# Emission timing of the deferred retention tails in the fused HGRN2 / retention / memory cross-attention layer kernel

A Trainium2 kernel in Tile, reviewed for correctness before it was run.

## The reference

~~~python
import jax, jax.numpy as jnp
from jax import lax
import numpy as np
D_MODEL = 1024
BATCH = 1
SEQ = 2048
DEPTH = 1
DEC_BATCH = 1
DEC_SEQ = 64
PAST_LEN = 1024
CHUNK = 64
SUB = 16
N_MEM = 256
EPS = 1e-6
ROPE_BASE = 10000.0
HG_H = 8
HG_DK = 128
HG_DV = 128
HG_KW = HG_H * HG_DK
HG_W = HG_H * HG_DV
RT_H = 4
RT_DK = 64
RT_DV = 128
RT_QK = RT_H * RT_DK
RT_W = RT_H * RT_DV
XA_H = 4
XA_DH = 128
XA_W = XA_H * XA_DH
D_MIX = HG_W + RT_W + XA_W
SPLIT_SIZES = (HG_KW, HG_KW, HG_W, HG_W, RT_QK, RT_QK, RT_W, RT_W, XA_W, XA_W)
D_IN = 2 * HG_KW + 2 * HG_W + 2 * RT_QK + 2 * RT_W + 2 * XA_W
kernel_name = "hgrn2_retention_memxattn_parallel_stream_step"
def _split_points():
    pts, acc = [], 0
    for s in SPLIT_SIZES[:-1]:
        acc += s
        pts.append(acc)
    return pts
def rms_norm(x, g):
    x32 = x.astype(jnp.float32)
    r = x32 * lax.rsqrt(jnp.mean(x32 * x32, axis=-1, keepdims=True) + EPS)
    return r * g.astype(jnp.float32)
def head_rms_norm(o, g):
    h, d = o.shape[-2], o.shape[-1]
    r = o * lax.rsqrt(jnp.mean(o * o, axis=-1, keepdims=True) + EPS)
    return r * g.astype(jnp.float32).reshape(h, d)
def head_group_norm(o, g):
    h, d = o.shape[-2], o.shape[-1]
    mu = jnp.mean(o, axis=-1, keepdims=True)
    c = o - mu
    r = c * lax.rsqrt(jnp.mean(c * c, axis=-1, keepdims=True) + EPS)
    return r * g.astype(jnp.float32).reshape(h, d)
def apply_rope(x, pos):
    half = x.shape[-1] // 2
    inv_freq = ROPE_BASE ** (-jnp.arange(half, dtype=jnp.float32) / half)
    ang = pos.astype(jnp.float32)[:, None] * inv_freq[None, :]
    cos, sin = jnp.cos(ang)[None, :, None, :], jnp.sin(ang)[None, :, None, :]
    x1, x2 = x[..., :half], x[..., half:]
    return jnp.concatenate([x1 * cos - x2 * sin, x1 * sin + x2 * cos], axis=-1)
def hgrn2_chunkwise(q, k, v, g, s0):
    b, t, h, dk = q.shape
    dv = v.shape[-1]
    nc, nsb = t // CHUNK, CHUNK // SUB
    def blk(a):
        return a.reshape(b, nc, nsb, SUB, h, a.shape[-1]).transpose(0, 4, 1, 2, 3, 5)
    q, k, v, g = blk(q), blk(k), blk(v), blk(g)
    gc = jnp.cumsum(g.reshape(b, h, nc, CHUNK, dk), axis=3).reshape(b, h, nc, nsb, SUB, dk)
    g_end = gc[..., -1, :]
    g_ref = jnp.concatenate([jnp.zeros_like(g_end[:, :, :, :1]), g_end[:, :, :, :-1]], axis=3)
    g_chunk = g_end[:, :, :, -1]
    q_ref = q * jnp.exp(gc - g_ref[..., None, :])
    k_ref = k * jnp.exp(g_ref[..., None, :] - gc)
    causal = jnp.tril(jnp.ones((SUB, SUB), dtype=bool))
    a_diag = jnp.where(causal, jnp.einsum('bhcaid,bhcajd->bhcaij', q_ref, k_ref), 0.0)
    o = jnp.einsum('bhcaij,bhcajv->bhcaiv', a_diag, v)
    k_end = k * jnp.exp(g_end[..., None, :] - gc)
    sb_lower = jnp.arange(nsb)[:, None] > jnp.arange(nsb)[None, :]
    mid = jnp.exp(jnp.where(sb_lower[..., None],
                            g_ref[:, :, :, :, None, :] - g_end[:, :, :, None, :, :], -jnp.inf))
    a_off = jnp.einsum('bhcaid,bhcaed,bhcejd->bhcaeij', q_ref, mid, k_end)
    o = o + jnp.einsum('bhcaeij,bhcejv->bhcaiv', a_off, v)
    k_chunk = k * jnp.exp(g_chunk[:, :, :, None, None, :] - gc)
    ds = jnp.einsum('bhcaid,bhcaiv->bhcdv', k_chunk, v)
    def step(s, inp):
        decay, d = inp
        return decay[..., None] * s + d, s
    s_fin, s_starts = lax.scan(step, s0, (jnp.moveaxis(jnp.exp(g_chunk), 2, 0), jnp.moveaxis(ds, 2, 0)))
    s_starts = jnp.moveaxis(s_starts, 0, 2)
    o = o + jnp.einsum('bhcaid,bhcdv->bhcaiv', q * jnp.exp(gc), s_starts)
    o = o.transpose(0, 2, 3, 4, 1, 5).reshape(b, t, h, dv)
    return o, s_fin
def retention_chunkwise(q, k, v, r0, chunk):
    b, t, h, dk = q.shape
    dv = v.shape[-1]
    nc = t // chunk
    log_gamma = jnp.log1p(-jnp.exp2(-5.0 - jnp.arange(h, dtype=jnp.float32)))
    pos = jnp.arange(chunk, dtype=jnp.float32)
    lg = log_gamma[:, None]
    intra = jnp.exp(lg[..., None] * jnp.abs(pos[:, None] - pos[None, :]))
    q_decay = jnp.exp(lg * (pos + 1.0))
    k_decay = jnp.exp(lg * (chunk - 1.0 - pos))
    chunk_decay = jnp.exp(log_gamma * chunk)
    qc = q.reshape(b, nc, chunk, h, dk)
    kc = k.reshape(b, nc, chunk, h, dk)
    vc = v.reshape(b, nc, chunk, h, dv)
    scores = jnp.einsum('bcihd,bcjhd->bchij', qc, kc) * intra
    o = jnp.einsum('bchij,bcjhv->bcihv', scores, vc)
    dr = jnp.einsum('bcjhd,hj,bcjhv->bchdv', kc, k_decay, vc)
    def step(r, d):
        return chunk_decay[:, None, None] * r + d, r
    r_fin, r_starts = lax.scan(step, r0, jnp.moveaxis(dr, 1, 0))
    r_starts = jnp.moveaxis(r_starts, 0, 1)
    o = o + jnp.einsum('bcihd,hi,bchdv->bcihv', qc, q_decay, r_starts)
    return o.reshape(b, t, h, dv), r_fin
def memory_kv(mem, mem_norm_g, w_mem_k, w_mem_v):
    m = rms_norm(mem, mem_norm_g)
    b = mem.shape[0]
    mk = (m @ w_mem_k.astype(jnp.float32)).reshape(b, N_MEM, XA_H, XA_DH)
    mv = (m @ w_mem_v.astype(jnp.float32)).reshape(b, N_MEM, XA_H, XA_DH)
    return mk, mv
def mixer_layer(x, pos, s_hg, s_rt, mem_k, mem_v, norm_g, w_in, lb, hg_norm_g, rt_norm_g, w_out):
    b, t, _ = x.shape
    f32 = jnp.float32
    h = rms_norm(x, norm_g)
    proj = h @ w_in.astype(f32)
    hg_q, hg_f, hg_i, hg_gate, rt_q, rt_k, rt_v, rt_gate, xa_q, xa_gate = jnp.split(proj, _split_points(), axis=-1)
    lb = lb.astype(f32)
    sig = jax.nn.sigmoid(hg_f)
    log_f = jnp.log(lb + (1.0 - lb) * sig)
    k_in = (1.0 - lb) * jax.nn.sigmoid(-hg_f)
    qa = jax.nn.silu(hg_q).reshape(b, t, HG_H, HG_DK)
    ka = k_in.reshape(b, t, HG_H, HG_DK)
    ga = log_f.reshape(b, t, HG_H, HG_DK)
    va = hg_i.reshape(b, t, HG_H, HG_DV)
    pad = (-t) % CHUNK
    pw = ((0, 0), (0, pad), (0, 0), (0, 0))
    o_hg, s_hg_new = hgrn2_chunkwise(jnp.pad(qa, pw), jnp.pad(ka, pw), jnp.pad(va, pw), jnp.pad(ga, pw),
                                     s_hg.astype(f32))
    o_hg = head_rms_norm(o_hg[:, :t], hg_norm_g).reshape(b, t, HG_W) * jax.nn.silu(hg_gate)
    rq = apply_rope(rt_q.reshape(b, t, RT_H, RT_DK), pos)
    rk = apply_rope(rt_k.reshape(b, t, RT_H, RT_DK), pos) * (RT_DK ** -0.5)
    rv = rt_v.reshape(b, t, RT_H, RT_DV)
    o_rt, s_rt_new = retention_chunkwise(rq, rk, rv, s_rt.astype(f32), min(CHUNK, t))
    o_rt = head_group_norm(o_rt, rt_norm_g).reshape(b, t, RT_W) * jax.nn.silu(rt_gate)
    xq = xa_q.reshape(b, t, XA_H, XA_DH) * (XA_DH ** -0.5)
    att = jax.nn.softmax(jnp.einsum('bthd,bmhd->bhtm', xq, mem_k.astype(f32)), axis=-1)
    o_xa = jnp.einsum('bhtm,bmhd->bthd', att, mem_v.astype(f32)).reshape(b, t, XA_W) * jax.nn.silu(xa_gate)
    mixed = jnp.concatenate([o_hg, o_rt, o_xa], axis=-1)
    out = x.astype(f32) + mixed @ w_out.astype(f32)
    return out, s_hg_new, s_rt_new
def setup_inputs(seed: int = 0) -> dict:
    key = jax.random.key(seed)
    ks = jax.random.split(key, 18)
    f32 = jnp.float32
    def nrm(k, shape, scale=1.0):
        return scale * jax.random.normal(k, shape, f32)
    return {
        "x_prompt": nrm(ks[0], (BATCH, SEQ, D_MODEL)),
        "x_sample": nrm(ks[1], (DEC_BATCH, DEC_SEQ, D_MODEL)),
        "mem_prompt": nrm(ks[2], (BATCH, N_MEM, D_MODEL)),
        "state_hgrn": nrm(ks[3], (DEPTH, DEC_BATCH, HG_H, HG_DK, HG_DV)),
        "state_ret": nrm(ks[4], (DEPTH, DEC_BATCH, RT_H, RT_DK, RT_DV), 4.0),
        "cache_mem_k": nrm(ks[5], (DEPTH, DEC_BATCH, N_MEM, XA_H, XA_DH)),
        "cache_mem_v": nrm(ks[6], (DEPTH, DEC_BATCH, N_MEM, XA_H, XA_DH)),
        "norm_g": 1.0 + nrm(ks[7], (DEPTH, D_MODEL), 0.02),
        "w_in": nrm(ks[8], (DEPTH, D_MODEL, D_IN), D_MODEL ** -0.5),
        "lb_logits": nrm(ks[9], (DEPTH + 1, HG_KW), 0.1),
        "hg_norm_g": 1.0 + nrm(ks[10], (DEPTH, HG_W), 0.02),
        "rt_norm_g": 1.0 + nrm(ks[11], (DEPTH, RT_W), 0.02),
        "mem_norm_g": 1.0 + nrm(ks[12], (DEPTH, D_MODEL), 0.02),
        "w_mem_k": nrm(ks[13], (DEPTH, D_MODEL, XA_W), D_MODEL ** -0.5),
        "w_mem_v": nrm(ks[14], (DEPTH, D_MODEL, XA_W), D_MODEL ** -0.5),
        "w_out": nrm(ks[15], (DEPTH, D_MIX, D_MODEL), D_MIX ** -0.5),
        "final_norm_g": 1.0 + nrm(ks[16], (D_MODEL,), 0.02),
    }
def reference(x_prompt, x_sample, mem_prompt, state_hgrn, state_ret, cache_mem_k, cache_mem_v,
              norm_g, w_in, lb_logits, hg_norm_g, rt_norm_g, mem_norm_g, w_mem_k, w_mem_v, w_out,
              final_norm_g):
    f32 = jnp.float32
    bp, tp, _ = x_prompt.shape
    ts = x_sample.shape[1]
    pos_p = jnp.arange(tp)
    pos_s = PAST_LEN + jnp.arange(ts)
    lb_all = jnp.cumsum(jax.nn.softmax(lb_logits.astype(f32), axis=0), axis=0)
    hp, hs = x_prompt, x_sample
    hg_p, rt_p, mk_p, mv_p, hg_s, rt_s = [], [], [], [], [], []
    for l in range(DEPTH):
        mk, mv = memory_kv(mem_prompt, mem_norm_g[l], w_mem_k[l], w_mem_v[l])
        hp, shg, srt = mixer_layer(hp, pos_p, jnp.zeros((bp, HG_H, HG_DK, HG_DV), f32),
                                   jnp.zeros((bp, RT_H, RT_DK, RT_DV), f32), mk, mv,
                                   norm_g[l], w_in[l], lb_all[l], hg_norm_g[l], rt_norm_g[l], w_out[l])
        hg_p.append(shg); rt_p.append(srt); mk_p.append(mk); mv_p.append(mv)
        hs, shg2, srt2 = mixer_layer(hs, pos_s, state_hgrn[l], state_ret[l], cache_mem_k[l], cache_mem_v[l],
                                     norm_g[l], w_in[l], lb_all[l], hg_norm_g[l], rt_norm_g[l], w_out[l])
        hg_s.append(shg2); rt_s.append(srt2)
    dt = x_prompt.dtype
    y_prompt = rms_norm(hp, final_norm_g).astype(dt)
    y_sample = rms_norm(hs, final_norm_g).astype(x_sample.dtype)
    new_state_hgrn_prompt = jnp.stack(hg_p).astype(dt)
    new_state_ret_prompt = jnp.stack(rt_p).astype(dt)
    new_mem_k_prompt = jnp.stack(mk_p).astype(dt)
    new_mem_v_prompt = jnp.stack(mv_p).astype(dt)
    new_state_hgrn_sample = jnp.stack(hg_s).astype(state_hgrn.dtype)
    new_state_ret_sample = jnp.stack(rt_s).astype(state_ret.dtype)
    return (y_prompt, y_sample, new_state_hgrn_prompt, new_state_ret_prompt, new_mem_k_prompt, new_mem_v_prompt,
            new_state_hgrn_sample, new_state_ret_sample)
_first_inputs = setup_inputs
def setup_inputs(seed=0):
    import zlib
    import numpy as np
    out = dict(_first_inputs(seed))
    spreads = {}
    factors = {'cache_mem_k': 2.681,
     'hg_norm_g': 7.837,
     'rt_norm_g': 8.0,
     'mem_norm_g': 2.885,
     'final_norm_g': 2.852}
    for name, (base, spread) in spreads.items():
        noise = np.random.default_rng([zlib.crc32(name.encode()), seed]).standard_normal(out[name].shape)
        drawn = base * np.exp(spread * noise) if base else spread * noise
        out[name] = __import__('jax').numpy.asarray(drawn.astype(out[name].dtype))
    for name, factor in factors.items():
        out[name] = (out[name] * factor).astype(out[name].dtype)
    return out
_narrow_inputs = setup_inputs
def setup_inputs(seed=0):
    out = dict(_narrow_inputs(seed))
    wider = {'hg_norm_g': 4.22, 'rt_norm_g': 5.3, 'mem_norm_g': 3.25, 'final_norm_g': 3.21}
    for name, times in wider.items():
        mean = out[name].mean()
        out[name] = (mean + times * (out[name] - mean)).astype(out[name].dtype)
    return out
_drawn_inputs = setup_inputs
def setup_inputs(seed=0):
    import zlib
    import numpy as np
    out = dict(_drawn_inputs(seed))
    spreads = {}
    factors = {}
    for name, (base, spread) in spreads.items():
        noise = np.random.default_rng([zlib.crc32(name.encode()), seed]).standard_normal(out[name].shape)
        drawn = base * np.exp(spread * noise) if base else spread * noise
        out[name] = __import__('jax').numpy.asarray(drawn.astype(out[name].dtype))
    for name, factor in factors.items():
        out[name] = (out[name] * factor).astype(out[name].dtype)
    return out
~~~

## The kernel before

This version deadlocked:

~~~text
DeadlockException: Deadlock detected!
Tile M_9003 (needed by I-9004, InstMemset from kernel.py::412) is waiting for a slot of tag 'M' (without tag= or offset=, a tile's tag is its name) of pool 'sm' (bufs=2); all of that tag's slots are held by M_8672, M_8795.
Tile whi_8586 (needed by I-8588, InstTensorCopy from kernel.py::208) is waiting for a slot of tag 'whi' (without tag= or offset=, a tile's tag is its name) of pool 'wpool' (bufs=6); all of that tag's slots are held by whi_7435, whi_7445, whi_8137, whi_8147, whi_8158, whi_8207.
Tile ob_8310 (needed by I-8312, InstMatmult from kernel.py::598) is waiting for a slot of tag 'ob' (without tag= or offset=, a tile's tag is its name) of pool 'p_o' (bufs=2); all of that tag's slots are held by ob_8262, ob_8305.
If the tiles on a line above must be live at the same time, raise bufs= for their tag or give some of them another tag.
  line 1192, in kernel: with tile.TileContext(nc) as tc:
~~~

Parts that the change does not touch are left out, as marked.

~~~python
from contextlib import ExitStack
import concourse.bass as bass
import concourse.tile as tile
from concourse import mybir
from concourse._compat import with_exitstack
F32 = mybir.dt.float32
F32R = mybir.dt.float32r
U8 = mybir.dt.uint8
AF = mybir.ActivationFunctionType
ALU = mybir.AluOpType
AX = mybir.AxisListType
PSUM = bass.MemoryType.PSUM
P = 128
D = 1024
KT = 8
SEQ = 2048
DEC = 64
NTOK = SEQ + DEC
PAST = 1024
NMEM = 256
SUB = 16
EPS = 1e-6
HQ, HF, HI, HG = 0, 1024, 2048, 3072
RQ, RK, RV, RG = 4096, 4352, 4608, 5120
XQ, XG = 5632, 6144
GROUPS = [
# ... lines 27 to 29 left out
E_OFF = [0, 128, 224, 288]
HP = 250
D_PR = 1.5
# ... lines 33 to 38 left out
N_WARM = 12
# ... lines 40 to 42 left out
D_ST = 4.5
# ... lines 44 to 46 left out
D_HG3 = 4.0
D_RT0 = 6.0
D_RT1 = 2.5
D_RT2 = 3.5
# ... lines 51 to 55 left out
def layer_kernel(ctx: ExitStack, tc: tile.TileContext, io: dict):
    nc = tc.nc
    V, S, G, T = nc.vector, nc.scalar, nc.gpsimd, nc.tensor
# ... lines 59 to 63 left out
    const = ctx.enter_context(tc.tile_pool(name="const", bufs=1))
    wk = ctx.enter_context(tc.tile_pool(name="wk", bufs=16))
    sm = ctx.enter_context(tc.tile_pool(name="sm", bufs=3))
    p_acc = ctx.enter_context(tc.tile_pool(name="p_acc", bufs=3, space=PSUM))
    p_tr = ctx.enter_context(tc.tile_pool(name="p_tr", bufs=2, space=PSUM))
    p_sc = ctx.enter_context(tc.tile_pool(name="p_sc", bufs=1, space=PSUM))
    p_o = ctx.enter_context(tc.tile_pool(name="p_o", bufs=2, space=PSUM))
    ph1 = ctx.enter_context(ExitStack())
    vpool = ph1.enter_context(tc.tile_pool(name="vpool", bufs=9))
    qep = ph1.enter_context(tc.tile_pool(name="qep", bufs=1))
    stt_p = ph1.enter_context(tc.tile_pool(name="stt_p", bufs=5))
    hpool = ph1.enter_context(tc.tile_pool(name="hpool", bufs=1))
    wpool = ph1.enter_context(tc.tile_pool(name="wpool", bufs=6))
    stp = ph1.enter_context(tc.tile_pool(name="stp", bufs=3))
    now = [0.0]
    pend = []
    def pe(us):
        now[0] += us
    def task(cls, gen, delay):
        prev = last.get(cls)
        t = {"t": now[0] + delay, "gen": gen, "prev": prev, "stage": 0}
# ... lines 85 to 107 left out
    def store(dst, src, delay=D_ST):
        def g():
            dma(dst, src)
            return
            yield
        task(None, g(), delay)
    wsrc = []
    wst, wt = {}, {}
    wpos = {"dma": 0, "split": 0, "credit": 0, "ahead": 1}
    allow = {}
    def w_fetch(now_=0):
        while wpos["dma"] < min(len(wsrc), wpos["split"] + max(now_, wpos["ahead"])):
            i = wpos["dma"]
            wst[i] = stp.tile([P, 1024], F32, tag="st", name="wst")
            dma(wst[i], wsrc[i][0])
            wpos["dma"] += 1
    def w_pump():
        while wpos["split"] < len(wsrc):
            i = wpos["split"]
            n, tag = wsrc[i][1:]
            if tag == "w":
# ... lines 129 to 131 left out
                hi = wpool.tile([P, 1024], F32R, tag="whi", name="whi")
                lo = wpool.tile([P, 1024], F32R, tag="wlo", name="wlo")
            elif tag == "v":
# ... lines 135 to 137 left out
                parts_ = [[vpool.tile([P, 512], F32R, tag="v", name="v") for _ in range(2)] for _ in range(2)]
# ... lines 139 to 168 left out
    cols = const.tile([P, 44], F32, name="cols")
    dma(cols, io["cols"])
    cst = const.tile([P, 396], F32, name="cst")
# ... lines 172 to 175 left out
    mask = const.tile([P, 512], U8, name="mask")
    ones = const.tile([P, P], F32, name="ones")
    G.memset(ones, 1.0)
    nhalf = const.tile([P, 4], F32, name="nhalf")
    G.memset(nhalf, -0.5)
    a_buf = []
    for i in range(2):
        a = const.tile([P, 512], F32, name=f"abuf{i}")
        V.memset(a, 0.0)
        a_buf.append(a)
    r2 = const.tile([P, 2, 256], F32, name="r2")
    G.memset(r2, 0.0)
    scb = p_sc.tile([P, 512], F32, name="scb")
    V.memset(scb, 0.0)
    warm = p_o.tile([P, 512], F32, tag="ob", name="warm")
    for _ in range(N_WARM):
        T.matmul(warm[:, 0:P], ones, ones, start=True, stop=True)
    s_prompt = [const.tile([P, P], F32, name=f"sp{h}") for h in range(8)]
    def slot(dt=F32):
        return wk.tile([P, 512], dt, tag="s", name="s")
    def small(n, tag):
        return sm.tile([P, n], F32, tag=tag, name=tag, bufs=2 if n == 32 else 3)
    def acc():
        return p_acc.tile([P, 512], F32, tag="acc", name="acc")
    def trp():
        return p_tr.tile([P, 512], F32, tag="tr", name="tr")
    def obank():
        return p_o.tile([P, 512], F32, tag="ob", name="ob")
# ... lines 204 to 266 left out
    def stats_g(chunks, c0, gap):
        for i, src in enumerate(chunks):
            L = src.shape[0]
# ... lines 270 to 279 left out
    def prep_load(xT, v=False):
# ... lines 281 to 283 left out
        for k0 in range(0, KT, per):
            st = vpool.tile([P, 512], F32, tag="v", name="xv") if v else slot()
# ... lines 286 to 345 left out
    def h_tile(tag):
        return [hpool.tile([P, KT, n], F32R, tag=f"{tag}{i}", name=f"h{tag}{i}") for i, n in enumerate({"a": (512, 512), "b": (640, 576)}[tag])]
# ... lines 348 to 356 left out
            else:
                out.append(io["x_sample"][0])
                o += DEC
        return out
    def subchunks(tok0, nt):
        out = []
        o = 0
        while o < nt:
            L = 128 if tok0 + o < SEQ else DEC
            out.append((o, L))
            o += L
        return out
    def gate_from(ps, nt):
        gs = slot()
        with tc.high_priority(offset=HP):
            S.activation(gs[:, 0:nt], ps[:, 0:nt], AF.Tanh, scale=0.5)
            V.scalar_tensor_tensor(out=gs[:, 0:nt], in0=gs[:, 0:nt], scalar=1.0, in1=ps[:, 0:nt], op0=ALU.add, op1=ALU.mult)
        return gs
    def bc(ap, shape):
        return ap.to_broadcast(shape)
    abi = [0]
    def hgrn_gemm(h, wf, wq, wg, ht, tok0, nt, vt, rel):
        subs = subchunks(tok0, nt)
        nch = len(subs)
        ntp = nch * 128
        nb = ntp // SUB
        nbr = nt // SUB
        psf = gemm_col(wf, ht, nt, rel)
        t_f = now[0]
        tf = slot()
        S.activation(tf[:, 0:nt], psf[:, 0:nt], AF.Tanh, scale=0.5)
        F = slot()
        Gt = slot()
        K = tf
        gv = Gt[:, 0:ntp].rearrange("p (n w) -> p n w", w=SUB)
        tv = tf[:, 0:ntp].rearrange("p (n w) -> p n w", w=SUB)
        G.memset(gv[:, :, SUB - 1:SUB], 1.0)
        V.tensor_scalar(out=F[:, 0:nt], in0=tf[:, 0:nt], scalar1=cb[:, h:h + 1], scalar2=ca[:, h:h + 1], op0=ALU.mult, op1=ALU.add)
        S.activation(gv[:, 0:nbr, 0:SUB - 1], tv[:, 0:nbr, 1:SUB], AF.Identity, scale=cb[:, h:h + 1], bias=ca[:, h:h + 1])
        S.activation(K[:, 0:nt], tf[:, 0:nt], AF.Identity, scale=cnb[:, h:h + 1], bias=cb[:, h:h + 1])
        if ntp > nt:
            G.memset(F[:, nt:ntp], 1.0)
            G.memset(gv[:, nbr:nb, 0:SUB - 1], 1.0)
            G.memset(K[:, nt:ntp], 0.0)
        for w in (1, 2, 4, 8):
            n = ntp // (2 * w)
            v4 = F[:, 0:ntp].rearrange("p (n t w) -> p n t w", t=2, w=w)
            V.tensor_tensor(out=v4[:, :, 1, :], in0=v4[:, :, 1, :], in1=bc(v4[:, :, 0, w - 1:w], [P, n, w]), op=ALU.mult)
            v4 = Gt[:, 0:ntp].rearrange("p (n t w) -> p n t w", t=2, w=w)
            V.tensor_tensor(out=v4[:, :, 0, :], in0=v4[:, :, 0, :], in1=bc(v4[:, :, 1, 0:1], [P, n, w]), op=ALU.mult)
        Te = small(32, "Te")[:, 0:nb].rearrange("p (c a) -> p c a", a=8)
        V.tensor_copy(Te, F[:, 0:ntp].rearrange("p (c a w) -> p c a w", a=8, w=SUB)[:, :, :, SUB - 1])
        rT = small(32, "rT")[:, 0:nb].rearrange("p (c a) -> p c a", a=8)
        V.reciprocal(out=rT, in_=Te)
        M = sm.tile([P, 4, 36], F32, tag="M", name="M", bufs=2)[:, 0:nch, :]
        G.memset(M[:, :, 1:35:11], 1.0)
        V.tensor_copy(M[:, :, 0:34:11], rT[:, :, 0:8:2])
        V.tensor_copy(M[:, :, 2:36:11], Te[:, :, 1:8:2])
        for s in range(3, 9):
            cnt = (9 - s + 1) // 2
            e1 = 11 * (cnt - 1) + 1
            V.tensor_tensor(out=M[:, :, s:s + e1:11], in0=M[:, :, s - 1:s - 1 + e1:11], in1=Te[:, :, s - 1:s - 1 + 2 * (cnt - 1) + 1:2], op=ALU.mult)
        Wd = small(4, "Wd")
        V.tensor_tensor(out=Wd[:, 0:nch], in0=Te[:, :, 0], in1=M[:, :, 8], op=ALU.mult)
        V.tensor_tensor(out=K[:, 0:ntp], in0=K[:, 0:ntp], in1=Gt[:, 0:ntp], op=ALU.mult)
        k4 = K[:, 0:ntp].rearrange("p (c e t w) -> p c e t w", e=4, t=2, w=SUB)
        V.tensor_tensor(out=k4[:, :, :, 1, :], in0=k4[:, :, :, 1, :],
                        in1=bc(rT[:, :, 1:8:2].rearrange("p c (e o) -> p c e o", o=1), [P, nch, 4, SUB]), op=ALU.mult)
        kch = Gt
        V.tensor_tensor(
            out=kch[:, 0:ntp].rearrange("p (c e w) -> p c e w", e=4, w=32),
            in0=K[:, 0:ntp].rearrange("p (c e w) -> p c e w", e=4, w=32),
            in1=bc(M[:, :, 8:36:9].rearrange("p c (e o) -> p c e o", o=1), [P, nch, 4, 32]), op=ALU.mult)
        poll()
        psq = gemm_col(wq, ht, nt, rel)
        Q = slot()
        S.activation(Q[:, 0:nt], psq[:, 0:nt], AF.Tanh, scale=0.5)
        V.scalar_tensor_tensor(out=Q[:, 0:nt], in0=Q[:, 0:nt], scalar=1.0, in1=psq[:, 0:nt], op0=ALU.add, op1=ALU.mult)
        if ntp > nt:
            G.memset(Q[:, nt:ntp], 0.0)
        V.tensor_tensor(out=Q[:, 0:ntp], in0=Q[:, 0:ntp], in1=F[:, 0:ntp], op=ALU.mult)
        Qe = qep.tile([P, 4, 320], F32, tag="Qe", name="Qe")
        q4 = Q[:, 0:ntp].rearrange("p (c a w) -> p c a w", a=8, w=SUB)
        for e in range(4):
            na = 8 - 2 * e
            V.tensor_tensor(
                out=Qe[:, 0:nch, E_OFF[e]:E_OFF[e] + na * SUB].rearrange("p c (a w) -> p c a w", w=SUB),
                in0=q4[:, :, 2 * e:8, :],
                in1=bc(M[:, :, 9 * e + 2 * e:9 * e + 8].rearrange("p c (a o) -> p c a o", o=1), [P, nch, na, SUB]), op=ALU.mult)
        qst = F
        c_from = 1 if tok0 == 0 else 0
        V.tensor_tensor(
            out=qst[:, 0:ntp].rearrange("p (c w) -> p c w", w=128)[:, c_from:, :],
            in0=Qe[:, c_from:nch, 0:128], in1=bc(Te[:, c_from:, 0:1], [P, nch - c_from, 128]), op=ALU.mult)
        poll()
        psg = gemm_col(wg, ht, nt, rel)
        gs = gate_from(psg, nt)
        task("hg", hgrn_tail(h, tok0, nt, vt, K, kch, Qe, qst, gs, Wd), max(0.5, t_f + D_HG0 - now[0]))
        poll()
    def hgrn_tail(h, tok0, nt, vt, K, kch, Qe, qst, gs, Wd):
        subs = subchunks(tok0, nt)
        nch = len(subs)
        ntp = nch * 128
        trk = trp()
        for c in range(nch):
            T.transpose(trk[:, c * 128:(c + 1) * 128], kch[:, c * 128:(c + 1) * 128], ident)
            pe(0.107)
        kT = slot()
        S.copy(kT[:, 0:ntp], trk[:, 0:ntp])
        for c in range(nch):
            for e in range(4):
                T.matmul(scb[32 * e:32 * e + 32, c * 128 + 32 * e:(c + 1) * 128], K[:, c * 128 + 32 * e:c * 128 + 32 * e + 32],
                         Qe[:, c, E_OFF[e]:E_OFF[e] + 128 - 32 * e], start=True, stop=True, tile_position=(0, 32 * e))
                pe((128 - 32 * e) / 600.0)
        A = a_buf[abi[0] % 2]
        abi[0] += 1
        V.copy_predicated(out=A[:, 0:ntp], mask=mask[:, 0:ntp], data=scb[:, 0:ntp])
        yield D_HG1
        db = obank()
        for c in range(nch):
            T.matmul(db[:, c * 128:(c + 1) * 128], kT[:, c * 128:(c + 1) * 128], vt[c], start=True, stop=True)
            pe(0.213)
        st = []
        for c, (o, L) in enumerate(subs):
            if tok0 + o == 0:
                prev = None
            elif L == DEC:
                prev = stt_p.tile([P, P], F32, tag="S", name="Ss")
                dma(prev, io["state_hgrn"][0, 0, h])
            elif c == 0:
                prev = stt_p.tile([P, P], F32, tag="S", name="Sc")
                G.tensor_copy(prev, s_prompt[h])
            else:
                prev = st[-1][1]
            if L == 128 and (c == nch - 1 or tok0 + o + 128 == SEQ):
                nxt = s_prompt[h]
            else:
                nxt = stt_p.tile([P, P], F32, tag="S", name="Sn")
            st.append((prev, nxt))
            d = db[:, c * 128:(c + 1) * 128]
            if prev is None:
                V.tensor_copy(nxt, d)
            else:
                V.scalar_tensor_tensor(out=nxt, in0=prev, scalar=Wd[:, c:c + 1], in1=d, op0=ALU.mult, op1=ALU.add)
            if L == DEC:
                store(io["o_shg_s"][0, 0, h], nxt, 2.0)
            elif tok0 + o + 128 == SEQ:
                store(io["o_shg_p"][0, 0, h], nxt, 2.0)
        yield D_HG2
        ob = obank()
        for c in range(nch):
            first = st[c][0] is None
            T.matmul(ob[:, c * 128:(c + 1) * 128], A[:, c * 128:(c + 1) * 128], vt[c], start=True, stop=first)
            pe(0.213)
            if not first:
                T.matmul(ob[:, c * 128:(c + 1) * 128], qst[:, c * 128:(c + 1) * 128], st[c][0], start=False, stop=True)
                pe(0.213)
        ss = small(4, "ss4")
        on = kT
        for c in range(nch):
            S.activation(on[:, c * 128:(c + 1) * 128], ob[:, c * 128:(c + 1) * 128], AF.Square, accum_out=ss[:, c:c + 1])
        rs = small(4, "rs4")
        rsqrt_small(rs[:, 0:nch], ss[:, 0:nch], nch, 1.0 / 128, 4 * EPS)
        V.tensor_tensor(
            out=on[:, 0:ntp].rearrange("p (c w) -> p c w", w=128),
            in0=ob[:, 0:ntp].rearrange("p (c w) -> p c w", w=128),
            in1=bc(rs[:, 0:nch].rearrange("p (c o) -> p c o", o=1), [P, nch, 128]), op=ALU.mult)
        yield D_HG3
        tro = trp()
        for c in range(nch):
            T.transpose(tro[:, c * 128:(c + 1) * 128], on[:, c * 128:(c + 1) * 128], ident)
            pe(0.107)
        V.scalar_tensor_tensor(out=gs[:, 0:nt], in0=tro[:, 0:nt], scalar=hgg[:, h:h + 1], in1=gs[:, 0:nt], op0=ALU.mult, op1=ALU.mult)
        store(mixT[h * 128:(h + 1) * 128, tok0:tok0 + nt], gs[:, 0:nt])
    def retention(ws, ht, tok0, nt, vt, R, dtab, last_tile):
        for c, (o, L) in enumerate(subchunks(tok0, nt)):
            t = tok0 + o
            ti = t // 128
            ct_ = sm.tile([P, 96], F32, tag="cs", name="cs", bufs=2)
            dma(ct_[0:L], io["rope"][ti, 0:L])
            cosb = ct_[0:L, 0:32].rearrange("p (a b) -> p a b", a=1)
            nsin = ct_[0:L, 32:64].rearrange("p (a b) -> p a b", a=1)
            sinb = ct_[0:L, 64:96].rearrange("p (a b) -> p a b", a=1)
            ps = gemm_tok(ws, ht, o, L, last_tile and o + L == nt)
            if L == DEC:
                pf = slot()
                fold(pf[0:L], ps)
                ps = pf
            r = slot()
            tmp = slot()
            V.tensor_tensor(out=r[0:L].rearrange("p (a b) -> p a b", b=32), in0=ps[0:L].rearrange("p (a b) -> p a b", b=32),
                            in1=bc(cosb, [L, 16, 32]), op=ALU.mult)
            pv = ps[0:L].rearrange("p (a t b) -> p a t b", t=2, b=32)
            tv = tmp[0:L].rearrange("p (a t b) -> p a t b", t=2, b=32)
            V.tensor_tensor(out=tv[:, :, 0, :], in0=pv[:, :, 1, :], in1=bc(nsin, [L, 8, 32]), op=ALU.mult)
            V.tensor_tensor(out=tv[:, :, 1, :], in0=pv[:, :, 0, :], in1=bc(sinb, [L, 8, 32]), op=ALU.mult)
            V.tensor_tensor(out=r[0:L], in0=r[0:L], in1=tmp[0:L], op=ALU.add)
            kd = slot()
            V.tensor_tensor(out=kd[0:L, 0:256].rearrange("p (h d) -> p h d", h=4), in0=r[0:L, 256:512].rearrange("p (h d) -> p h d", h=4),
                            in1=bc(kdec[L][0:L].rearrange("p (h o) -> p h o", o=1), [L, 4, 64]), op=ALU.mult)
            task("rt", retention_tail(t, L, vt[c], r, kd, R[0 if L == 128 else 1], dtab), D_RT0)
            poll()
    def retention_tail(t, L, v, r, kd, R, dtab):
        first = t == 0
        sample = L == DEC
        tr = trp()
        for j in range(4):
            T.transpose(tr[:, j * 128:j * 128 + L], r[0:L, j * 128:(j + 1) * 128], ident[0:L, 0:L])
            pe(0.107)
        trv = tr.rearrange("p (j l) -> p j l", j=4)
        q2 = q2b[(t // 128) % 2]
        S.copy(q2[:, :, 0:L], trv[:, 0:2, 0:L])
        kq = slot()
        kqv = kq.rearrange("p (a b) -> p a b", a=4)
        S.copy(kqv[:, 0:2, 0:L], trv[:, 2:4, 0:L])
        if not first:
            V.tensor_tensor(out=kqv[:, 2:4, 0:L], in0=trv[:, 0:2, 0:L], in1=qdec[:, :, 0:L], op=ALU.mult)
        yield D_RT1
        sc2 = (scb, obank())
        for p in range(2):
            for hh in range(2):
                sl = slice(64 * hh, 64 * hh + 64)
                T.matmul(sc2[hh][0:L, p * 128:p * 128 + L], kqv[sl, p, 0:L], q2[sl, p, 0:L], start=True, stop=True)
            pe(0.3)
        sd = slot()
        sdv = sd.rearrange("p (a b) -> p a b", a=4)
        for hh in range(2):
            V.tensor_tensor(out=sdv[0:L, hh:4:2, 0:L], in0=sc2[hh].rearrange("p (a b) -> p a b", a=4)[0:L, 0:2, 0:L],
                            in1=dtab.rearrange("p (a b) -> p a b", a=4)[0:L, hh:4:2, 0:L], op=ALU.mult)
        db = obank()
        dv = db[:, 0:256].rearrange("p (a b) -> p a b", a=2)
        for h in range(4):
            p, hh = h // 2, h % 2
            T.matmul(dv[64 * hh:64 * hh + 64, p, :], kd[0:L, h * 64:(h + 1) * 64], v[0:L, h * 128:(h + 1) * 128], start=True, stop=True)
            pe(0.213)
        yield D_RT2
        ob2 = (obank(), trp())
        for p in range(2):
            if not first:
                for hh in range(2):
                    sl = slice(64 * hh, 64 * hh + 64)
                    T.matmul(ob2[hh][0:L, p * 128:(p + 1) * 128], kqv[sl, 2 + p, 0:L], R[sl, p, 128 * hh:128 * hh + 128], start=True, stop=False)
                pe(0.3)
            for hh in range(2):
                h = 2 * p + hh
                T.matmul(ob2[hh][0:L, p * 128:(p + 1) * 128], sdv[0:L, h, 0:L], v[0:L, h * 128:(h + 1) * 128], start=first, stop=True)
                pe(0.213)
        for hh in range(2):
            sl = slice(64 * hh, 64 * hh + 64)
            if first:
                V.tensor_copy(R[sl, :, 128 * hh:128 * hh + 128], dv[sl])
            else:
                for p in range(2):
                    blk = R[sl, p, 128 * hh:128 * hh + 128]
                    V.scalar_tensor_tensor(out=blk, in0=blk, scalar=gcol[L][sl, p:p + 1], in1=dv[sl, p, :], op0=ALU.mult, op1=ALU.add)
        if sample or t + 128 == SEQ:
            dst = io["o_srt_s"] if sample else io["o_srt_p"]
            for h in range(4):
                p, hh = h // 2, h % 2
                store(dst[0, 0, h], R[64 * hh:64 * hh + 64, p, 128 * hh:128 * hh + 128], 2.0)
        mu = small(4, "mu")
        for hh in range(2):
            V.tensor_reduce(out=mu[0:L, hh:4:2], in_=ob2[hh][0:L, 0:256].rearrange("p (a b) -> p a b", a=2), axis=AX.X, op=ALU.add)
        V.tensor_scalar(out=mu[0:L], in0=mu[0:L], scalar1=1.0 / 128, scalar2=None, op0=ALU.mult)
        cc = slot()
        ccv = cc[0:L].rearrange("p (a b) -> p a b", a=4)
        for hh in range(2):
            V.tensor_tensor(out=ccv[:, hh:4:2, :], in0=ob2[hh][0:L, 0:256].rearrange("p (a b) -> p a b", a=2),
                            in1=bc(mu[0:L, hh:4:2].rearrange("p (a o) -> p a o", o=1), [L, 2, 128]), op=ALU.subtract)
        ss = small(4, "ss4")
        junk = slot()
        for h in range(4):
            S.activation(junk[0:L, h * 128:(h + 1) * 128], cc[0:L, h * 128:(h + 1) * 128], AF.Square, accum_out=ss[0:L, h:h + 1])
        rs = small(4, "rs4")
        rsqrt_small(rs[0:L], ss[0:L], 4, 1.0 / 128, EPS)
        V.tensor_tensor(out=ccv, in0=ccv, in1=bc(rs[0:L].rearrange("p (a o) -> p a o", o=1), [L, 4, 128]), op=ALU.mult)
        gr = slot()
        grv = gr.rearrange("p (a b) -> p a b", a=4)[:, :, 0:L]
        blk = mixT[1024:1536, t:t + L].rearrange("(a p) l -> p a l", p=P)
        dma(grv, blk)
        yield D_RT3
        tro = trp()
        for h in range(4):
            T.transpose(tro[:, h * 128:h * 128 + L], cc[0:L, h * 128:(h + 1) * 128], ident[0:L, 0:L])
            pe(0.107)
        V.tensor_tensor(out=grv, in0=grv, in1=tro.rearrange("p (a b) -> p a b", a=4)[:, :, 0:L], op=ALU.mult)
        store(blk, grv)
    def kv_fetch(ktsrc, vsrc):
        kr = slot()
        dma(kr[:, 0:256], ktsrc)
        dma(kr[:, 256:512].rearrange("p (m d) -> p m d", m=2), vsrc.rearrange("(m p) d -> p m d", p=P))
        return kr
    def kv_split(kr):
        kt = slot(F32R)
        split(kt[:, 0:256], kt[:, 256:512], kr[:, 0:256])
        vv = slot(F32R)
        split(vv[:, 0:256], vv[:, 256:512], kr[:, 256:512])
        return kt, vv
    SC = 128.0 ** -0.5
    def attention(h, wq, wg, ht, tok0, nt, kv_p, kv_s, rel):
        psq = gemm_col(wq, ht, nt, rel)
        qh = slot(F32R)
        ql = slot(F32R)
        with tc.high_priority(offset=HP):
            split(qh[:, 0:nt], ql[:, 0:nt], psq[:, 0:nt])
        sh = {}
        task("xa", att_tail(h, tok0, nt, kv_p, kv_s, qh, ql, sh), D_XA0)
        poll()
        psg = gemm_col(wg, ht, nt, rel)
        sh["gs"] = gate_from(psg, nt)
        poll()
    def att_tail(h, tok0, nt, kv_p, kv_s, qh, ql, sh):
        subs = subchunks(tok0, nt)
        pes = []
        i = 0
        while i < len(subs):
            pr = subs[i:i + 2]
            if len(pr) == 2 and pr[1][1] != pr[0][1]:
                pr = pr[:1]
            L = pr[0][1]
            n = len(pr)
            kt, _ = kv_s if L == DEC else kv_p
            sb = obank()
            for j, (o, _) in enumerate(pr):
                k = 0
                for a, b in ((qh, 0), (ql, 0), (qh, 256)):
                    T.matmul(sb[0:L, j * 256:(j + 1) * 256], a[:, o:o + L], kt[:, b:b + 256], start=(k == 0), stop=(k == 2))
                    pe(0.107)
                    k += 1
            nm = small(2, "nm")
            V.tensor_reduce(out=nm[0:L, 0:n], in_=sb[0:L, 0:n * 256].rearrange("p (a b) -> p a b", b=256), axis=AX.X, op=ALU.max)
            V.tensor_scalar(out=nm[0:L, 0:n], in0=nm[0:L, 0:n], scalar1=-SC, scalar2=None, op0=ALU.mult)
            pex = slot()
            sum_ = small(2, "sum")
            for j in range(n):
                S.activation(pex[0:L, j * 256:(j + 1) * 256], sb[0:L, j * 256:(j + 1) * 256], AF.Exp, bias=nm[0:L, j:j + 1], scale=SC,
                             accum_out=sum_[0:L, j:j + 1])
            rc = small(2, "rc")
            V.reciprocal(out=rc[0:L, 0:n], in_=sum_[0:L, 0:n])
            for j in range(n):
                V.tensor_scalar(out=pex[0:L, j * 256:(j + 1) * 256], in0=pex[0:L, j * 256:(j + 1) * 256], scalar1=rc[0:L, j:j + 1], scalar2=None, op0=ALU.mult)
            for j, (o, _) in enumerate(pr):
                pes.append((pex, j, o, L))
            i += n
        yield D_XA1
        pT = [trp(), trp()]
        for m in range(2):
            for pex, j, o, L in pes:
                T.transpose(pT[m][:, o:o + L], pex[0:L, j * 256 + m * 128:j * 256 + (m + 1) * 128], ident[0:L, 0:L])
                pe(0.107)
        ph, pl = [], []
        for m in range(2):
            a, b = slot(F32R), slot(F32R)
            split(a[:, 0:nt], b[:, 0:nt], pT[m][:, 0:nt])
            ph.append(a)
            pl.append(b)
        yield D_XA2
        while "gs" not in sh:
            yield 1.0
        gs = sh["gs"]
        po = acc()
        np_ = min(nt, SEQ - tok0)
        segs = [(0, np_, kv_p)]
        if np_ < nt:
            segs.append((np_, nt, kv_s))
        for a0, a1, kv in segs:
            vv = kv[1]
            k = 0
            for m in range(2):
                for w, r in ((0, ph), (0, pl), (256, ph)):
                    T.matmul(po[:, a0:a1], vv[:, w + m * 128:w + (m + 1) * 128], r[m][:, a0:a1], start=(k == 0), stop=(k == 5))
                    pe(max(a1 - a0, 256) / 2400.0)
                    k += 1
        V.scalar_tensor_tensor(out=gs[:, 0:nt], in0=po[:, 0:nt], scalar=0.5, in1=gs[:, 0:nt], op0=ALU.mult, op1=ALU.mult)
        store(mixT[1536 + h * 128:1536 + (h + 1) * 128, tok0:tok0 + nt], gs[:, 0:nt])
    q2b = [const.tile([P, 2, 256], F32, name=f"q2b{i}") for i in range(2)]
    for i in range(2):
        G.memset(q2b[i], 0.0)
    hmap = {}
    hdone = {}
    def h_get(gi, i):
        while not hdone[gi, i][0]:
            pe(0.1)
            poll()
        return hmap[gi, i]
    def prep_tile(gi, i, gap, sts=None, tot=None, delay=0):
        tok0, nt = GROUPS[gi][i]
        if i == 0:
            ht = h_tile("a")
        elif i == 1:
            hmap["b"] = h_tile("b")
            ht = [b_[:, :, 0:nt] for b_ in hmap["b"]]
        else:
            ht = [b_[:, :, 256:256 + nt] for b_ in hmap["b"]]
            hstk.append(hmap["b"][0][:, :, 512:640])
        done = [False]
        g = prep_h(ht, [L for _, L in subchunks(tok0, nt)], tok0 // 128, io["xT"][:, tok0:tok0 + nt], sts, tot, delay, gap, done)
        task(None, g, 0)
        hmap[gi, i] = ht
        hdone[gi, i] = done
    rsall = const.tile([P, 20], F32, name="rsall")
    t0 = const.tile([P, 8], F32, name="t0")
    V.tensor_tensor(out=t0, in0=cols[:, 0:8], in1=cols[:, 8:16], op=ALU.subtract)
    S.activation(t0, t0, AF.Tanh, scale=0.5)
    ca = const.tile([P, 8], F32, name="ca")
    cb = const.tile([P, 8], F32, name="cb")
    cnb = const.tile([P, 8], F32, name="cnb")
    hgg = const.tile([P, 12], F32, name="hgg")
# ... lines 765 to 790 left out
    def w_hi():
        i = wpos["split"] + len(held)
        hi = wpool.tile([P, 1024], F32R, tag="whi", name="whi")
        lo = wpool.tile([P, 1024], F32R, tag="wlo", name="wlo")
# ... lines 795 to 882 left out
    for k in range(KT):
        x = vpool.tile([P, 512], F32, tag="v", name="x1")
# ... lines 885 to 916 left out
    def mk_fin():
# ... lines 918 to 931 left out
        V.tensor_copy(mask, maskf)
    task(None, mk_fin(), 0)
    raw0 = []
    def mix_fetch(o, L, early):
        out = []
        for q in range(0, 4, 1 if early else 2):
            if early:
                m = vpool.tile([P, 512], F32, tag="v", name="mv").rearrange("p (k l) -> p k l", k=4)
                n = 1
            else:
                m = stp.tile([P, 1024], F32, tag="st", name="mst").rearrange("p (k l) -> p k l", k=8)
# ... lines 943 to 947 left out
    def y_load(o, raw):
        L = 128 if o < SEQ else DEC
# ... lines 950 to 952 left out
        else:
            xq = qep.tile([P, 4, 320], F32, tag="Qe", name="xq").rearrange("p a b -> p (a b)")
# ... lines 955 to 968 left out
    for gi, tiles in enumerate(GROUPS):
        hts = [h_get(gi, 0)]
        def v_group(c0):
            ws = w_get(4)
            out = []
            for (tok0, nt), ht in zip(tiles, hts):
                vs = []
                for o, L in subchunks(tok0, nt):
                    ps = gemm_tok(ws, ht, o, L, tok0 + o + L == tiles[-1][0] + tiles[-1][1])
                    v = vpool.tile([P, 512], F32, tag="v", name="v")
# ... lines 979 to 1010 left out
        def ret_group():
            vts = v_group(RV)
            dtab = slot()
            dma(dtab, io["dtab"])
            r2s = None
            if gi == 1:
# ... lines 1017 to 1021 left out
            ws = w_get(4)
            for (tok0, nt), ht, vt in zip(tiles, hts, vts):
                retention(ws, ht, tok0, nt, vt, (r2, r2s), dtab, (tok0, nt) == tiles[-1])
        krs = {}
        def kv_pre(h):
# ... lines 1027 to 1048 left out
        def hg_half(hb):
            vts = v_group(HI + hb * 512)
            for h in range(4 * hb, 4 * hb + 4):
                wf, wq, wg = w_get(3)
                if h == 7:
                    kv_pre(0)
                for (tok0, nt), ht, vt in zip(tiles, hts, vts):
                    hgrn_gemm(h, wf, wq, wg, ht, tok0, nt, [v[:, (h % 4) * 128:(h % 4 + 1) * 128] for v in vt], (tok0, nt) == tiles[-1])
        rt_gates()
        ret_group()
        hg_half(0)
        hg_half(1)
        if gi == 0:
            task(None, stats_g(x_chunks(1024, 1088), 8, 4.0), 0)
        for hs in ((0,), (1,), (2, 3)) if gi == 0 else ((0,), (1,), (2,), (3,)):
            xa_heads(hs)
# ... lines 1065 to 1095 left out
    for i_, o in enumerate(order):
        L = 128 if o < SEQ else DEC
# ... lines 1098 to 1112 left out
_INS = ["x_prompt", "x_sample", "mem_prompt", "state_hgrn", "state_ret", "cache_mem_v",
        "final_norm_g"]
_OUTS = [
# ... lines 1116 to 1124 left out
def _consts():
# ... lines 1126 to 1146 left out
    mask = np.tile((j <= i[None]).astype(np.float32), (1, 4))
# ... lines 1148 to 1150 left out
    rope = np.concatenate([np.cos(ang), -np.sin(ang), np.sin(ang)], 1).astype(np.float32).reshape(17, 128, 96)
    return {"cst": cst, "dtab": dt, "mask": np.ascontiguousarray(mask), "rope": rope}
def _layouts(inputs):
    import numpy as np
# ... lines 1155 to 1177 left out
def kernel(**inputs):
# ... lines 1179 to 1187 left out
    for name, a in arrays.items():
        io[name] = nc.dram_tensor(name, a.shape, mybir.dt.from_np(a.dtype), kind="ExternalInput").ap()
    for name, shape in _OUTS:
        io[name] = nc.dram_tensor(name, shape, F32, kind="ExternalOutput").ap()
# ... lines 1192 to 1198 left out
~~~

## The change

The kernel emits dense GEMMs and slots deferred "tails" between them, using an estimated TensorE clock `now` and per-stage delays. This version gives the 64-token sample chunk of retention its own start delay, `D_RT0 + 2.0`, and leaves the 128-token chunks at `D_RT0`. The sample chunk's projection is shorter than the others, so its tail otherwise follows closely on the tail of the last prompt chunk. Starting it later spaces the two tails so that they take turns on the two-bank `ob` PSUM pool.

~~~diff
--- before.py
+++ after.py
@@ -553,9 +553,9 @@
             V.tensor_tensor(out=r[0:L], in0=r[0:L], in1=tmp[0:L], op=ALU.add)
             kd = slot()
             V.tensor_tensor(out=kd[0:L, 0:256].rearrange("p (h d) -> p h d", h=4), in0=r[0:L, 256:512].rearrange("p (h d) -> p h d", h=4),
                             in1=bc(kdec[L][0:L].rearrange("p (h o) -> p h o", o=1), [L, 4, 64]), op=ALU.mult)
-            task("rt", retention_tail(t, L, vt[c], r, kd, R[0 if L == 128 else 1], dtab), D_RT0)
+            task("rt", retention_tail(t, L, vt[c], r, kd, R[0 if L == 128 else 1], dtab), D_RT0 if L == 128 else D_RT0 + 2.0)
             poll()
     def retention_tail(t, L, v, r, kd, R, dtab):
         first = t == 0
         sample = L == DEC
~~~

## The check

The check is the build for the chip, then a run in the instruction-level simulator with its race detector on. The run must end, and the outputs must be finite and agree with the reference within bounds. The ways it can end:

A. it passes
B. a data race: two accesses to the same memory (SBUF, PSUM or DRAM) that nothing orders, a PSUM bank conflict among them
C. a semaphore race: a wait that different increments can meet, or an increment or clear that is not ordered with a wait and can change what the wait sees
D. deadlock or hang: instructions wait on each other for ever, whether the build finds the cycle, the simulator stops, or the run times out
E. NaN or inf turns up in an output or on the way
F. wrong values: finite, but they differ from the reference by more than the check allows
G. a read of memory that was never written or still holds another tile's data, or an access out of bounds
H. the build refuses the kernel: no space, an operand or instruction that the hardware rules do not allow, or a check of the builder such as low-precision accumulation
I. the chip stops the program with an error

## The review, before the run

The edit changes only when one generator starts. Operands, shapes and arithmetic stay the same, so the first question is slot order.

**`ob` (`p_o`, bufs=2): the reported deadlock.**
- The stuck matmul, line 598, is the first write of `ob2 = (obank(), trp())` in a retention tail. Retention runs early in each group, so an id this late puts it in group 1.
- `ob_8305`, four matmuls, then `ob_8310` matches `db = obank()` and its four `dv` matmuls, followed by a stage-2 `ob2`.
- `sc2[1]` of the tail owning `ob_8305` would then be about id 8297, which leaves `ob_8262` to an earlier stage.
- It cannot easily be an earlier `ob2[0]`. Releasing 8297 needs `sd` written, and in tag order `sd` comes after that tail's `cc`, whose first write already reads `ob2[0]`.
- The consistent reading is that `ob_8262` is `db` of prompt chunk t=1920, `ob_8305` is `db` of the sample chunk, and `ob_8310` is `ob2[0]` of t=1920.
- A `db` lives until the `R` update (`in1=dv[sl, p, :]`), which must follow the `ob2` matmuls that read old `R`. Two live `db` tiles therefore leave no bank for either `ob2`.
- The other two lines follow from this. `whi` waits on the later HI GEMMs, which stand behind the stuck matmul in PE's order. `M` waits on later `hgrn_gemm` work.

**Why only the sample pair.**
- A 128-token chunk costs about 24 × 0.213 = 5.1 µs plus interleaved tail work, so its stage 1 falls after its predecessor's stage 2.
- The weight ids 8137, 8147, 8158 suggest about four matmuls per weight for the sample, so 16 × 0.213 = 3.4 µs.
- From task creation, the sample's stage 1 is due at 6 + 2.5 = 8.5 µs and the predecessor's stage 2 at 6 + 2.5 + 3.5 = 12 µs. The margin is 3.4 + x − 3.5, where x is tail work emitted in between. That is close to zero.

**After the edit.**
- The nominal margin becomes about 1.9 µs + x.
- Ids suggest that `poll()` also runs inside GEMMs, roughly every 0.6 µs, so 2 µs shifts the sample by at least one poll.
- Expected order: stage 2 of t=1920 (frees its `db`, then `ob2[0]` after `cc`), sample `sc2[1]`, sample `db`, sample `ob2`. At most two `ob` tiles are live and each release depends on earlier work.

**Later consequences of the delay.**
- `vpool`, 9 bufs: HI `v[8]` needs RV `v[8]`, read last in the sample's stage 2. That still lands in the first few of nine HI GEMMs, before `v[8]` is written. Safe.
- `wk` "s", 16 bufs: sample `r` and `kd` live 2 µs longer. The heavy `hgrn_gemm` users start after about 46 µs of HI GEMMs. Safe.
- `tr`, 2 bufs: `ob2[1]`, the sample's `tr` and `tro` are each drained by already emitted V or S work. Safe.
- `q2b` alternates on `(t // 128) % 2`; t=2048 takes index 0 and t=1920 takes 1. No new clash.
- `scb` is shared, but its reads into `sd` are ordered by tracked dependencies.

**Races.** Tile derives the semaphores, and emission order still keeps each tail's reads of `R` before its update. The sample uses its own `r2s`. The `scb` and `ob` score outputs sit in different banks, so the two row tiles do not collide; the Trainium skill's PSUM page warns about row tiles sharing a bank.

**Numerics and uninitialised reads.** For L=64, slices stay `[0:L]`; `kqv[:, 2:4]` is written because `first` is false. Unchanged.

**Least trust:** the ordering rule in the omitted body of `task`/`poll`. If each due time is taken from the poll that ran the stage, the margin depends on poll placement. A second slot cycle later in group 1 could also have been hidden behind this one. The omitted `fold` and stacked-sample path are a smaller doubt.

Chances: A 67%, B 2%, C 1%, D 22%, E 1%, F 4%, G 1%, H 1%, I 1%.

Forecast: A.

## The result

The version failed with a data race.

~~~text
PsumBankConflict: PSUM bank conflict (core 0): PE WRITE(tr_8373) and the earlier PE WRITE(tr_8373) both use PSUM bank 3, partitions 0-31, and nothing orders them: the earlier instruction is PE instruction #4604 and engine PE is only synchronized with PE instructions through #4580. PSUM collision: two Tensor Engine matmuls from different row tiles (stationary operands at SBUF partitions 64 and 0, tiling mode 64x64) write the same PSUM bank quadrant (partitions 0-63 and 0-63) without ordering. The PE array runs different row tiles of one tiling mode concurrently; on trn2 this is NRT error 1004 (PSUM_COLLISION) at 4 or more fp32 columns per matmul and silently wrong sums at 1-2 columns. Order the two with a semaphore wait, or put them on different banks. (neuron-cc's scheduler fences such pairs, in a pass concourse does not run; Tile serializes the accesses to each PSUM bank.)
Prior Instruction I-8375 :  PE Matmult wait:S[DMAHW5_49]>=464 out=[dt.float32@tr_8373_set:[[512, 64], [1, 128]]] in=[dt.float32@s_7458_set+32896:[[512, 64], [1, 128]], dt.float32@s_8291_set+33024:[[512, 64], [1, 64]]] start_tensor_calc=True stop_tensor_calc=False tile_size=(64, 64) tile_position=(64, 0) 
Current Instruction I-8377 :  PE Matmult out=[dt.float32@tr_8373_set:[[512, 64], [1, 128]]] in=[dt.float32@v_7451_set+128:[[512, 64], [1, 128]], dt.float32@s_8339_set+128:[[512, 64], [1, 64]]] start_tensor_calc=False stop_tensor_calc=True tile_size=(64, 64) tile_position=(0, 0)  update:S[PE_49]+=3
~~~

## The repair

A later version passed the same check. Against the failing version:

~~~diff
--- before.py
+++ after.py
@@ -588,19 +588,19 @@
         for h in range(4):
             p, hh = h // 2, h % 2
             T.matmul(dv[64 * hh:64 * hh + 64, p, :], kd[0:L, h * 64:(h + 1) * 64], v[0:L, h * 128:(h + 1) * 128], start=True, stop=True)
             pe(0.213)
         yield D_RT2
         ob2 = (obank(), trp())
         for p in range(2):
             if not first:
                 for hh in range(2):
-                    sl = slice(64 * hh, 64 * hh + 64)
+                    sl = slice(0, P) if sample else slice(64 * hh, 64 * hh + 64)
                     T.matmul(ob2[hh][0:L, p * 128:(p + 1) * 128], kqv[sl, 2 + p, 0:L], R[sl, p, 128 * hh:128 * hh + 128], start=True, stop=False)
                 pe(0.3)
             for hh in range(2):
                 h = 2 * p + hh
                 T.matmul(ob2[hh][0:L, p * 128:(p + 1) * 128], sdv[0:L, h, 0:L], v[0:L, h * 128:(h + 1) * 128], start=first, stop=True)
                 pe(0.213)
         for hh in range(2):
             sl = slice(64 * hh, 64 * hh + 64)
             if first:
~~~

## Why

**The fault.** It is in stage 2 of `retention_tail`, in lines that the change does not touch.

- `ob2 = (obank(), trp())` gives head parity `hh` = 1 one bank, and two matmuls accumulate into it per `p`.
- The first contracts over `kqv[sl, 2 + p, 0:L]` with `sl = slice(64 * hh, 64 * hh + 64)`. For `hh` = 1 its stationary operand starts at partition 64.
- The second contracts over `sdv[0:L, h, 0:L]`, which starts at partition 0 and has `L` rows.

With `L` = 64 (the sample chunk) both have 64 rows and 64 output partitions. They run in one tiling mode, 64x64, at row tiles 64 and 0, and write the same bank and the same partitions 0–63.

**Tying the message to the trip.**

- In I-8375, `s_7458_set+32896` is 64·512 + 128. That is partition 64, column 128, so it is `R[sl, p, 128 * hh:...]` with `p` = 0, `hh` = 1.
- `s_8291_set+33024` is 64·512 + 256, which is `kqv[64:128, 2, 0:64]`.
- In I-8377, `s_8339_set+128` and `v_7451_set+128` are `sdv[0:64, 1, 0:64]` and `v[0:64, 128:256]`, so `h` = 1.
- The flags agree: `start=True, stop=False`, then `start_tensor_calc=False stop_tensor_calc=True`.

I-8377 prints no wait, and the tool counts PE as synchronized with itself only through #4580, while the earlier write is #4604. The pair is therefore unordered.

**What is not flagged.** For `hh` = 0 both matmuls start at partition 0, which is one row tile. For `L` = 128 the first is a 64-row matmul and the second uses all 128 rows, so they are not two row tiles of one mode. The repaired version keeps that prompt form and passes.

**The change's part.** There is no `yield` between the two matmuls, so `D_RT0 + 2.0` cannot create or remove the pair. The earlier version has the same lines, but its build stopped at the slot deadlock. This version got through the build, so the simulator could reach them. That the earlier version, had it built, would have raised the same conflict is inferred from the code and was not run.

**The repair.** The only altered line is `sl = slice(0, P) if sample else slice(64 * hh, 64 * hh + 64)`.

- For the sample chunk the state matmul now contracts over all 128 partitions from partition 0. No matmul into `ob2[1]` then comes from row tile 64. This also removes the mirror pair, in which `p` = 1's state matmul follows `p` = 0's second matmul into the same bank.
- It is a cure, because the second row tile is gone. The check has not merely been satisfied by a different order.
- The sum stays right only if the extra 64 rows add zero. `R` is block diagonal: the update writes only `R[sl, p, 128 * hh:128 * hh + 128]`, and `r2` starts from `G.memset(r2, 0.0)`.
- The sample state's own setup is in lines left out; the passing run supports that its other blocks are zero.
- All 128 partitions of `kqv[:, 2:4, 0:L]` are written by the `qdec` multiply, since `first` is false there.

**Not settled.** The tool text says "Tile serializes the accesses to each PSUM bank", yet this pair got no wait; the output does not say why. Whether a smaller delay would also have cleared the deadlock was not run.

## On a chip

Possibly: the Trainium skill's PSUM page reports that writes from different row tiles of one tiling mode into one bank and quadrant raise error 1004 at 4 or more fp32 columns, and these matmuls write 128. Whether I-8375 and I-8377 would really overlap in time, with I-8376 between them in row tile 0, is shown by nothing here.

## The review in hindsight

The review held the right rule and stopped one stage early. It wrote "The `scb` and `ob` score outputs sit in different banks, so the two row tiles do not collide", which is true of stage 1, and did not put the same question to `ob2` in stage 2. There the two writers of `ob2[1]` are printed a few lines apart: `kqv[sl, 2 + p, 0:L]` from partition 64 and `sdv[0:L, h, 0:L]` from partition 0. Setting `L` = 64 makes both 64 rows by 64 columns.

Two things left the matter unchecked. "Tile derives the semaphores" was written without asking whether it covers two PE writes to one bank. "Unchanged" was right for the numerics and uninitialised reads it was applied to, but the review made no check of `ob2` for races at `L` = 64, although the only run shown of that code had stopped at the build, so the simulator had not tested it.

Its slot analysis gave no false alarm: this version did get past the deadlock found at build. That result does not confirm its account of which tile held which bank.

## What to carry to other kernels

When a change clears a build-time deadlock, review the unchanged code as well: a build failure means that the simulator has tested nothing behind it. For every PSUM bank that several matmuls write, in the same columns or not, list each one's start partition and row count, and repeat the list for the short tail chunk. Two matmuls whose 64-row operands start at partitions 0 and 64, with 64 output partitions each, are different row tiles of one mode and must not share a bank quadrant unordered. Where the operand is block diagonal with written zeros, contracting over all 128 partitions can remove the second row tile; check that the added rows of the other operand are written and finite as well, since zero times NaN is not zero.
